# A change to a kernel

A Trainium2 kernel in Tile for eight cores. Each change is traced through the code before it is run; then its result is given, and at the end why.

## The inputs

From the reference program:

~~~python
D_MODEL = 2048
BATCH = 1
SEQ = 1024
DEPTH = 1
CTX_LEN = 256
GRID_W = 64
D_MIX = D_MODEL
D_RWKV = D_MIX // 2
D_POOL = D_MIX - D_RWKV
HEAD_DIM = 64
N_HEADS = D_RWKV // HEAD_DIM
N_DIR = 2
LORA_W = 64
LORA_A = 64
POOL_WINDOWS = (2, 4, 8, 16)
N_POOL_GROUPS = len(POOL_WINDOWS)
POOL_GROUP = D_POOL // N_POOL_GROUPS
N_SHIFT = 3 * D_RWKV + N_DIR * (LORA_W + LORA_A)
O_G_RWKV = N_SHIFT
O_POOL = O_G_RWKV + D_RWKV
O_G_POOL = O_POOL + D_POOL
D_IN = O_G_POOL + D_POOL
RMS_EPS = 1e-6
LNX_EPS = 64e-5
kernel_name = "hybrid_rwkv7_pool_parallel_heads"
_first_inputs = setup_float32
_narrow_inputs = setup_float32
~~~

The reference program's inputs, by name, type and shape, before any split over the cores:

~~~text
x: bfloat16 [1, 1024, 2048]
c: bfloat16 [1, 2048]
ctx: bfloat16 [1, 256, 2048]
c_ctx: bfloat16 [2048]
norm_g: bfloat16 [1, 2048]
w_ada: bfloat16 [1, 2048, 6144]
b_ada: bfloat16 [1, 6144]
w_in: bfloat16 [1, 2048, 6400]
shift_mu: bfloat16 [1, 2, 3328]
w0: bfloat16 [1, 2, 1024]
w_up: bfloat16 [1, 2, 64, 1024]
a0: bfloat16 [1, 2, 1024]
a_up: bfloat16 [1, 2, 64, 1024]
k_k: bfloat16 [1, 1024]
k_a: bfloat16 [1, 1024]
r_k: bfloat16 [1, 16, 64]
lnx_g: bfloat16 [1, 1024]
lnx_b: bfloat16 [1, 1024]
w_pool: bfloat16 [1, 4, 256, 256]
pool_scale: bfloat16 [1, 1024]
w_out: bfloat16 [1, 2048, 2048]
final_g: bfloat16 [2048]
~~~

## The kernel

This version passes the check below. Parts that the changes do not touch are left out, as marked.

~~~python
import numpy as np
import ml_dtypes
from concourse import bass, mybir
BF = mybir.dt.bfloat16
F32 = mybir.dt.float32
ACTF = mybir.ActivationFunctionType
ALU = mybir.AluOpType
NB = ml_dtypes.bfloat16
KAP = float(np.exp(-0.5))
GROUPS = [list(range(8))]
O_LORA = 3072
O_G = 3328
# ... lines 13 to 31 left out
def _consts():
    eye = np.eye(128, dtype=np.float32)
# ... lines 34 to 41 left out
    for d in (0, 1):
        st = up_s if d == 0 else up_s.T
        inc = up_i if d == 0 else up_i.T
# ... lines 45 to 49 left out
    cst = np.concatenate([eye, i64, bd, cm, mask, ones2], 1)
    pools = []
    for w in (2, 4, 8, 16):
# ... lines 53 to 57 left out
        m -= np.eye(64)
        pools.append(np.kron(np.eye(2), m))
    return cst.astype(NB), np.stack(pools).astype(NB).reshape(4 * 128, 128)
C_EYE, C_I64, C_BD, C_CM, C_MASK, C_ON2, C_END = 0, 128, 192, 320, 448, 832, 834
def kernel(tc, ins, outs):
# ... lines 63 to 67 left out
    pid = nc.partition_id()
    from contextlib import ExitStack
    es = ExitStack()
    with es:
        big = es.enter_context(tc.sbuf_pool(name="big", bufs=1))
# ... lines 73 to 84 stand in the diff
                    inst.ins, dep.ins.name, mybir.DependencyInfo(mybir.DependencyClass.Sync, mybir.DependencyReason.DATA), reason="order"
                )
        KB = 1024
        XT = [big.tile([128, 8, 8, 160], BF, name=f"XT{i}", offset=20 * KB * i) for i in range(2)]
        WOFF = {6: 40, 7: 44, 1: 48, 2: 52, 0: 56, 3: 60, 4: 64, 5: 68}
        W = {b: big.tile([128, 16, 128], BF, name=f"W{b}", offset=o * KB) for b, o in WOFF.items() if o < 56}
        def wtile(b):
            W[b] = big.tile([128, 16, 128], BF, name=f"W{b}", offset=WOFF[b] * KB)
        WADA = big.tile([128, 16, 2, 256], BF, name="WADA", offset=72 * KB)
        Z_SCP, Z_DW, Z_PT, Z_AR, Z_WT, Z_RAW = 72 * KB, 87 * KB, 92 * KB, 98 * KB + 512, 118 * KB + 512, 128 * KB + 512
        xo = big.tile([128, 2048], BF, name="xo", offset=Z_AR)
        xc = big.tile([128, 2048], BF, name="xc", offset=Z_AR + 4 * KB)
        xn = big.tile([128, 2048], BF, name="xn", offset=Z_AR + 8 * KB)
        XO = [big.tile([128, 8, 160], BF, name=f"XO{i}", offset=Z_AR + 12 * KB + 2560 * i) for i in range(2)]
        junk = big.tile([128, 2048], BF, name="junk", offset=Z_WT)
        LG = big.tile([128, 8, 2, 160], BF, name="LG", offset=Z_WT + 4 * KB)
        nc.sync.dma_start(out=xo[:], in_=ins["x"][0, :, :])
        nc.sync.dma_start(out=xc[0:32, :], in_=ins["ctx"][0, :, :])
        cst = sb.tile([128, C_END], BF, name="cst")
        nc.scalar.dma_start(out=cst[:], in_=cst_d[:, :])
        eye = cst[:, C_EYE : C_EYE + 128]
        i64 = cst[:, C_I64 : C_I64 + 64]
        bdones = cst[:, C_BD : C_BD + 128]
# ... lines 108 to 131 left out
        bada = sb.tile([2, 3, 256], BF, name="bada")
        nc.scalar.dma_start(
            out=bada[:],
            in_=ins["b_ada"][:, :].rearrange("o (j c) -> o j c", j=3)[:, :, bass.ds(pid * 256, 256)].to_broadcast([2, 3, 256]),
        )
        VT = {}
        def vtrans(vr, n, nm):
            vps = psum([128, 64], "pj", BF)
            nc.tensor.transpose(vps[:, 0:n], vr[0:n, :], eye[0:n, 0:n])
            V = sb.tile([128, 64], F32, name="V" + nm)
            nc.vector.tensor_copy(V[:, 0:n], vps[:, 0:n])
            VT[nm] = V
        def col(name, j=0, n=1):
            nm, b = row[name]
            return VT[nm][:, b + j : b + j + n]
        def wada(j, dst):
            return nc.sync.dma_start(
                out=dst, in_=ins["w_ada"][0, :, bass.ds(pid * 256 + 2048 * j, 256)].rearrange("(k p) c -> p k c", p=128)
            )
        def wload(blk, eng=None):
            off = {1: 1024, 2: 2048, 0: 0, 3: O_G, 4: O_GP}
            if blk >= 6:
                sl = slice(O_LORA + 128 * (blk - 6), O_LORA + 128 * (blk - 5))
            else:
                sl = bass.ds(pid * 128 + off[blk], 128)
            return (eng or nc.sync).dma_start(out=W[blk][:], in_=ins["w_in"][0, :, sl].rearrange("(k p) c -> p k c", p=128))
# ... lines 158 to 164 stand in the diff
        for src, P in ((xo, 128), (xc, 32)):
            ss = tp.tile([128, 1], F32, name="ss", tag="ss")
            nc.scalar.activation(junk[0:P, :], src[0:P, :], ACTF.Square, accum_out=ss[0:P, :])
            nc.vector.tensor_scalar(out=ss[0:P, :], in0=ss[0:P, :], scalar1=1.0 / 2048, scalar2=1e-6, op0=ALU.mult, op1=ALU.add)
            rs = tp.tile([128, 1], F32, name="rs", tag="rs")
            nc.gpsimd.tensor_tensor(out=rs[0:P, :], in0=ss[0:P, :], in1=ph[0:P, 0:1], op=ALU.pow)
            rss.append(rs)
        vr2, n2 = vecs(
            [
                (
                    "mu",
                    ins["shift_mu"][0, :, 0:3072].rearrange("m (j c) -> m j c", j=3)[:, :, bass.ds(pid * 128, 128)],
# ... lines 177 to 192 left out
        xot = []
        for (src, P, dst0), rs in zip(((xo, 128, 0), (xc, 32, 128)), rss):
            nc.vector.tensor_scalar(out=xn[0:P, :], in0=src[0:P, :], scalar1=rs[0:P, :], scalar2=None, op0=ALU.mult)
            for g in range(4):
# ... lines 197 to 200 left out
                eng = nc.vector.tensor_copy if g % 2 == 0 else nc.scalar.copy
# ... lines 202 to 204 left out
        for i, nm in enumerate(("c", "cc")):
# ... lines 206 to 208 left out
            nc.vector.tensor_scalar(out=sg[:], in0=sg[:], scalar1=0.5, scalar2=0.5, op0=ALU.mult, op1=ALU.add)
            nc.vector.tensor_tensor(out=cs[:, :, i], in0=sg[:], in1=cv, op=ALU.mult)
        mo = sb.tile([2, 512], F32, name="mo")
        mps = psum([2, 512], "pj")
        for k in range(16):
            nc.tensor.matmul(mps[:], lhsT=cs[:, k, :], rhs=WADA[:, k, :, :].rearrange("p j c -> p (j c)"), start=(k == 0), stop=(k == 15))
        nc.vector.tensor_tensor(out=mo[:], in0=mps[:], in1=bada[:, 0:2, :].rearrange("p j c -> p (j c)"), op=ALU.add)
        MA = big.tile([2, 8, 512], F32, name="MA", offset=56 * KB)
        with tc.collective(replica_groups=GROUPS, shared_outs=[XT[0][:], MA[:], XT[1][:]], sems=3) as cc:
            i0 = cc.remote_dma_broadcast_einops(XT[0][:], XO[0][:], remote_sem=cc.sems[0], repeat="R p k t -> S p R k t")
            i1 = cc.remote_dma_broadcast_einops(MA[:], mo[:], remote_sem=cc.sems[1], repeat="R p f -> S p R f")
            i2 = cc.remote_dma_broadcast_einops(XT[1][:], XO[1][:], remote_sem=cc.sems[2], repeat="R p k t -> S p R k t")
            cc.wait_inc(cc.sems[0], i0, acquire=[XT[0][:]])
            cc.wait_inc(cc.sems[1], i1, acquire=[MA[:]])
            cc.wait_inc(cc.sems[2], i2, acquire=[XT[1][:]])
        MSC = sb.tile([128, 16, 2], F32, name="MSC")
        MSH = sb.tile([128, 16, 2], F32, name="MSH")
        eye2 = sb.tile([2, 2], F32, name="eye2")
        nc.vector.tensor_copy(eye2[:], eye[0:2, 0:2])
        ngx = sb.tile([128, 8, 4], F32, name="ngx")
        for i in range(2):
            nc.vector.tensor_copy(
                ngx[:].rearrange("p r (b i) -> p r b i", i=2)[:, :, :, i], col("ng", 0, 16).rearrange("p (r b) -> p r b", b=2)
            )
        mtp = psum([128, 8, 2, 2, 2], "pj")
        for r in range(8):
# ... lines 235 to 241 stand in the diff
            scalar=1.0,
            in1=ngx[:],
            op0=ALU.add,
            op1=ALU.mult,
        )
        def modulate(dst, src, k, ctx):
            nc.vector.tensor_scalar(
                out=dst, in0=src, scalar1=MSC[:, k, ctx : ctx + 1], scalar2=MSH[:, k, ctx : ctx + 1], op0=ALU.mult, op1=ALU.add
            )
# ... lines 251 to 265 stand in the diff
        nc.gpsimd.dma_start(out=pm[:], in_=pm_d[bass.ds((pid // 2) * 128, 128), :])
        wup = sb.tile([128, 128], BF, name="wup")
        aup = sb.tile([128, 128], BF, name="aup")
        nc.gpsimd.dma_start(out=wup[:], in_=ins["w_up"][0, :, :, :].rearrange("d r c -> (d r) c"))
        nc.gpsimd.dma_start(out=aup[:], in_=ins["a_up"][0, :, :, :].rearrange("d r c -> (d r) c"))
        vtrans(vr2, n2, "2")
        D = sb.tile([128, 40], F32, name="D")
# ... lines 273 to 278 left out
        def ts(o, i, s1, s2):
            nc.vector.tensor_scalar(out=o, in0=i, scalar1=s1, scalar2=s2, op0=ALU.mult, op1=ALU.add)
# ... lines 281 to 286 left out
        DG = sb.tile([128, 5, 3, 128], BF, name="DG")
        for bi, (nm, j) in enumerate((("r", 0), ("k", 0), ("v", 0), ("l", 0), ("l", 1))):
            m0, m1 = (col("mul", j), col("mul", 2 + j)) if nm == "l" else (col("mu", "rkv".index(nm)), col("mu", 3 + "rkv".index(nm)))
            t = dnew(f"mt{bi}")
            nc.vector.tensor_tensor(out=t, in0=m0, in1=m1, op=ALU.add)
# ... lines 292 to 300 left out
        RAW = {}
        def raw(nm, off):
            t = big.tile([128, 1284], BF, name="raw_" + nm, offset=off)
            for c0 in (0, 257, 258, 1283):
                nc.gpsimd.memset(t[:, c0 : c0 + 1], 0.0)
            RAW[nm] = t
            return t
        def rhs_lat(k, g):
            return XT[k // 8][:, 4 * g : 4 * g + 4, k % 8, 0:128]
        def pmm(p, blk, g, k, tok=None):
            rhs = XT[k // 8][:, :, k % 8, 128:160] if g < 0 else rhs_lat(k, g)
            nc.tensor.matmul(p[:], lhsT=W[blk][:, k, :], rhs=rhs, start=(k == 0), stop=(k == 15))
        def proj(blk, g):
            p = psum([128, 256 if g < 0 else 512], "pj")
            for k in range(16):
                pmm(p, blk, g, k)
            return p
        def raw_out(t, g, p):
            if g < 0:
                nc.scalar.copy(t[:, 1:257], p[:])
            else:
                nc.scalar.copy(t[:, 259 + 512 * g : 259 + 512 * g + 512], p[:])
        SPAN = {-1: (1, 256, 0), 0: (259, 512, 256), 1: (771, 512, 768)}
        def shift(t, bi, g):
            o, nn, _ = SPAN[g]
            p = psum([128, nn], "pj")
# ... lines 327 to 373 stand in the diff
                for c2 in range(2):
                    nc.tensor.transpose(tps[:, c2, :], WPR[:, k, c2 * 128 : (c2 + 1) * 128], eye)
                nc.any.tensor_copy(WPT[:, :, k * 128 : (k + 1) * 128], tps[:])
            for kg in range(4):
                wps = psum([128, 4, 128], "pj")
                for j in range(4):
                    k = kg * 4 + j
                    for c2 in range(2):
                        nc.tensor.matmul(
# ... lines 383 to 395 stand in the diff
        nc.gpsimd.memset(smask[:], 1.0)
        for cix in range(8):
            nc.gpsimd.memset(smask[:, cix * 65 : cix * 65 + 1], 0.0)
        PT = {}
        for nm, dt, z in (("cum", F32, 0), ("sgp", F32, 2080), ("ep", BF, 4160), ("em", BF, 5216)):
            PT[nm] = big.tile([128, 520], dt, name=nm, offset=Z_PT + z)
        def prep(g):
            _, nn, t0 = SPAN[g]
            nch = nn // 64
            c0 = t0 // 64
            def t2(nm, dt=BF, w=None):
                return tp.tile([128, 512 if w is None else w], dt, name=nm, tag=nm, bufs=1)
            ks = t2("ks")
            p = shift(RAW["k"], 1, g)
            nc.scalar.copy(ks[:, 0:nn], p[:])
            p = shift(RAW["v"], 2, g)
            nc.scalar.copy(vs[:, t0 : t0 + nn], p[:])
            if g >= 0:
                rs_ = t2("rs_")
                p = shift(RAW["r"], 0, g)
                nc.scalar.copy(rs_[:, 0:nn], p[:])
            vbp = psum([128, nch, 64], "pj")
            for cix in range(nch):
                cols = slice(t0 + cix * 64, t0 + cix * 64 + 64)
                for h in range(2):
# ... lines 421 to 427 stand in the diff
            nc.vector.tensor_scalar(out=kn[:, 0:nn], in0=ks[:, 0:nn], scalar1=dc("nkk"), scalar2=None, op0=ALU.mult)
            ntk = nn // 128
            np_ = psum([128, 8], "pj")
            for j in range(ntk):
                nc.tensor.matmul(np_[:, 2 * j : 2 * j + 2], lhsT=sq[:, 128 * j : 128 * j + 128], rhs=ones2, start=True, stop=True)
            nf = tp.tile([128, 8], F32, name="nf", tag="nf")
            nc.vector.tensor_scalar(out=nf[:, 0 : 2 * ntk], in0=np_[:, 0 : 2 * ntk], scalar1=1e-24, scalar2=None, op0=ALU.max)
            nr = tp.tile([128, 8], F32, name="nr", tag="nr")
            nc.gpsimd.tensor_tensor(out=nr[:, 0 : 2 * ntk], in0=nf[:, 0 : 2 * ntk], in1=ph[:, 0 : 2 * ntk], op=ALU.pow)
            nrb = tp.tile([128, 8, 64], BF, name="nrb", tag="nrb")
            nc.vector.tensor_copy(nrb[:, 0 : 2 * ntk, :], nr[:, 0 : 2 * ntk].unsqueeze(2).to_broadcast([128, 2 * ntk, 64]))
            rp = psum([128, nn], "pj")
            for j in range(ntk):
                nc.tensor.matmul(
                    rp[:, 128 * j : 128 * j + 128],
                    lhsT=nrb[:, 2 * j : 2 * j + 2, :].rearrange("p a b -> p (a b)"),
                    rhs=eye,
# ... lines 445 to 448 left out
            nc.vector.tensor_tensor(out=kkn[:, 0:nn], in0=rp[:], in1=kn[:, 0:nn], op=ALU.mult)
            kds = []
            for d in range(2):
                zp = psum([128, nn], "pj")
                nc.tensor.matmul(zp[:], lhsT=wup[64 * d : 64 * d + 64, :], rhs=DWT[64 * d : 64 * d + 64, t0 : t0 + nn], start=True, stop=True)
# ... lines 454 to 503 left out
                nc.vector.tensor_scalar(out=na[:, 0:nn], in0=ta[:, 0:nn], scalar1=-0.5, scalar2=-0.5, op0=ALU.mult, op1=ALU.add)
                u = t2("u")
                nc.vector.tensor_scalar(out=u[:, 0:nn], in0=ta[:, 0:nn], scalar1=dc("kah"), scalar2=dc("ka1"), op0=ALU.mult, op1=ALU.add)
                kd = t2(f"kd{d}")
                nc.vector.tensor_tensor(out=kd[:, 0:nn], in0=ks[:, 0:nn], in1=u[:, 0:nn], op=ALU.mult)
                kds.append(kd)
                b_ = t2("b_")
                nc.vector.tensor_tensor(out=b_[:, 0:nn], in0=kkn[:, 0:nn], in1=na[:, 0:nn], op=ALU.mult)
                def v3(t):
                    return t[:, 0:nn].rearrange("p (c e) -> p c e", e=64)
                cs_ = slice(c0, c0 + nch)
                nc.vector.tensor_tensor(out=AR[d][:, cs_, 1, :], in0=v3(kkn), in1=epv[:, :, eo : eo + 64], op=ALU.mult)
                nc.vector.tensor_tensor(out=BK[d][:, cs_, 0, :], in0=v3(b_), in1=emv[:, :, io : io + 64], op=ALU.mult)
                nc.vector.tensor_tensor(out=BK[d][:, cs_, 1, :], in0=v3(kd), in1=emv[:, :, io : io + 64], op=ALU.mult)
                if g >= 0:
                    nc.vector.tensor_tensor(out=AR[d][:, cs_, 0, :], in0=v3(rs_), in1=epv[:, :, io : io + 64], op=ALU.mult)
            if g >= 0:
                kt = t2("kt")
                nc.vector.tensor_tensor(out=kt[:, 0:nn], in0=kds[0][:, 0:nn], in1=kds[1][:, 0:nn], op=ALU.add)
                nc.vector.tensor_tensor(out=rkd[:, t0 - 256 : t0 - 256 + nn], in0=kt[:, 0:nn], in1=rs_[:, 0:nn], op=ALU.mult)
        MIXR = sb.tile([128, 8, 128], BF, name="MIXR")
        MIXP = sb.tile([128, 8, 128], BF, name="MIXP")
        gto = sb.tile([2, 256], F32, name="gto")
        def chunk(i, d):
            return i if d == 0 else (3 - i if i < 4 else 23 - i)
        def vtok(i0):
# ... lines 530 to 556 stand in the diff
                nc.sync.dma_start(out=WO[kk_][:], in_=ins["w_out"][0, kk_ * 128 : kk_ * 128 + 128, :])
        def a2a(src, dst):
            with tc.collective(replica_groups=GROUPS, shared_outs=[dst[:]], sems=1) as cc:
                inc = cc.remote_dma_broadcast_einops(dst[:], src[:], remote_sem=cc.sems[0], rearrange="R p S c -> S p R c")
                cc.wait_inc(cc.sems[0], inc, acquire=[dst[:]])
        mm = nc.tensor.matmul
        m3 = mask.rearrange("p (a b) -> p a b", b=64)
        def unit(i0):
            t4 = tp.tile([128, 2, 2, 4, 64], BF, name="t4", tag="t4", bufs=3)
            par = (i0 // 2) % 2
            for q in range(2):
                i = i0 + q
                for h in range(2):
                    hs = slice(64 * h, 64 * h + 64)
                    p = psum([128, 7, 64], "sc")
                    for d in range(2):
                        c = chunk(i, d)
                        o = p[64 * d : 64 * d + 64]
                        A_, B_, K_ = AR[d][hs, c, 1, :], BK[d][hs, c, 0, :], BK[d][hs, c, 1, :]
                        I_ = i64[hs, :]
# ... lines 577 to 580 left out
                        mm(o[:, 5:7, :], lhsT=A_, rhs=BK[d][hs, c, :, :], start=True, stop=True)
                        mm(o[:, 2, :], lhsT=A_, rhs=I_, start=True, stop=True)
                    nc.vector.tensor_tensor(out=t4[:, h, q, :, :], in0=p[:, 3:7, :], in1=m3[:, 2:6, :], op=ALU.mult)
                    nc.scalar.copy(SCP[:, i, h, :, :], p[:, 0:3, :])
                yield
            def stage(nblk, emit, dst=None):
                res = []
                for r in range(2):
                    p = psum([128, 2, nblk, 64], "nm%d" % r)
# ... lines 590 to 596 stand in the diff
                return res
            def at(res, r, j, q):
                return res[j][64 * r : 64 * r + 64, q]
            def t4v(r, j, q):
                return t4[64 * r : 64 * r + 64, j, q]
# ... lines 602 to 610 left out
            cur = stage(3, e1)
            yield
            def e2(r, j, q, o, cur=cur):
                t = at(cur, r, j, q)
# ... lines 615 to 619 left out
            cur = stage(3, e2)
            yield
# ... lines 622 to 627 left out
            cur = stage(2, e3)
# ... lines 629 to 634 left out
            cur = stage(1, e4)
# ... lines 636 to 642 left out
            cur = stage(4, e5)
# ... lines 644 to 651 left out
            cur = stage(3, e6)
            yield
            for d in range(2):
                p = psum([128, 2, 2, 64], "nm%d" % d)
                for h in range(2):
                    for q in range(2):
                        o = p[64 * h : 64 * h + 64, q]
                        t = at(cur, d, h, q)
                        mm(o[:, 0, :], lhsT=t[:, 2, :], rhs=t[:, 0, :], start=True, stop=True)
                        mm(o[:, 1, :], lhsT=t[:, 1, :], rhs=t[:, 0, :], start=True, stop=True)
                eng = nc.scalar.copy if d == 0 else nc.vector.tensor_copy
                eng(WT[d][:, i0 : i0 + 2, :, :], p[:])
            yield
        YSr = []
        def yscore():
            YS = big.tile([128, 16, 2, 2, 64], BF, name="YS", offset=Z_DW)
            YSr.append(YS)
            for c0 in (8, 12, 4, 16):
                for h in range(2):
                    hs = slice(64 * h, 64 * h + 64)
                    p = psum([128, 4, 2, 64], "sc")
                    for j in range(4):
                        for d in range(2):
                            o = p[64 * d : 64 * d + 64, j]
                            R_ = AR[d][hs, c0 + j, 0, :]
                            mm(o[:, 0, :], lhsT=BK[d][hs, c0 + j, 0, :], rhs=R_, start=True, stop=True)
                            mm(o[:, 1, :], lhsT=BK[d][hs, c0 + j, 1, :], rhs=R_, start=True, stop=True)
                    nc.vector.tensor_tensor(
                        out=YS[:, c0 - 4 : c0, h, :, :],
                        in0=p[:],
                        in1=m3[:, 0:2, :].unsqueeze(1).to_broadcast([128, 4, 2, 64]),
# ... lines 683 to 714 stand in the diff
            def lat(t):
                return t.rearrange("p (q n) -> p q n", q=4)[:, sel, :]
            def q2(t):
                return t.rearrange("p (q n) -> p q n", q=2)
            YS = YSr[0]
            yp = psum([128, 8, 64], "sc")
            for j, c in enumerate(chs):
# ... lines 722 to 732 stand in the diff
            nc.vector.tensor_copy(yb[:], y2)
            sq = tp.tile([128, 512], BF, name="ysq", tag="kd0", bufs=1)
            nc.scalar.activation(sq[:], y2, ACTF.Square)
            np_ = psum([128, 8], "sc")
            for j in range(4):
                mm(np_[:, 2 * j : 2 * j + 2], lhsT=sq[:, 128 * j : 128 * j + 128], rhs=ON2V[:], start=True, stop=True)
            nf = tp.tile([128, 8], F32, name="nf", tag="nf")
            nc.vector.tensor_scalar(out=nf[:], in0=np_[:], scalar1=64e-5, scalar2=None, op0=ALU.add)
            nr = tp.tile([128, 8], F32, name="nr", tag="nr")
            nc.gpsimd.tensor_tensor(out=nr[:], in0=nf[:], in1=ph[:, 0:8], op=ALU.pow)
            yield
            bp = psum([128, 512], "sc")
            mm(bp[:], lhsT=BONW[:], rhs=lat(rkd[:]), start=True, stop=True)
            bo = tp.tile([128, 512], BF, name="bo", tag="u", bufs=1)
            nc.vector.tensor_tensor(out=q2(bo[:]), in0=q2(bp[:]), in1=lat(vs[:, 256:1280]), op=ALU.mult)
            nrb = tp.tile([128, 8, 64], BF, name="nrb", tag="nrb")
            nc.vector.tensor_copy(nrb[:], nr[:].unsqueeze(2).to_broadcast([128, 8, 64]))
            rp = psum([128, 512], "sc")
            for j in range(4):
                mm(rp[:, 128 * j : 128 * j + 128], lhsT=nrb[:, 2 * j : 2 * j + 2, :].rearrange("p a b -> p (a b)"), rhs=eye, start=True, stop=True)
            yn = tp.tile([128, 512], BF, name="yn", tag="kd1", bufs=1)
            nc.vector.tensor_tensor(out=yn[:], in0=rp[:], in1=yb[:], op=ALU.mult)
            yield
            yg = tp.tile([128, 512], BF, name="yg", tag="kkn", bufs=1)
            nc.vector.tensor_scalar(out=yg[:], in0=yn[:], scalar1=col("lnx_g"), scalar2=col("lnx_b"), op0=ALU.mult, op1=ALU.add)
            ys = tp.tile([128, 512], BF, name="ys", tag="b_", bufs=1)
            nc.vector.tensor_tensor(out=ys[:], in0=yg[:], in1=bo[:], op=ALU.add)
            nc.vector.tensor_tensor(
                out=lat(MIXR[:].rearrange("p s t -> p (s t)")),
                in0=q2(ys[:]),
                in1=lat(rowz[:]),
                op=ALU.mult,
            )
            yield
# ... lines 767 to 773 stand in the diff
                            yield
                    th = tp.tile([128, 512], BF, name="gth", tag="gth", bufs=1)
                    nc.scalar.activation(th[:], p[:], ACTF.Tanh, scale=0.5)
# ... lines 777 to 790 stand in the diff
                    out=MIXP[:, 4 * g : 4 * g + 4, :],
                    in0=q[:].rearrange("p (a b) -> p a b", b=128),
                    scalar=col("pool_scale"),
                    in1=gpsil[:, 512 * g : 512 * g + 512].rearrange("p (a b) -> p a b", b=128),
                    op0=ALU.mult,
                    op1=ALU.mult,
                )
                yield
            WADG = big.tile([128, 16, 256], BF, name="WADG", offset=60 * KB)
            wada(2, WADG[:])
            load_wo(range(0, 10))
# ... lines 802 to 848 stand in the diff
            cc.wait_inc(cc.sems[0], inc, acquire=[GTR[:]])
        for _ in post(slice(0, 4, 3), [4, 5, 6, 7, 16, 17, 18, 19]):
            pass
        MX[0] = big.tile([128, 8, 128], BF, name="MX0", offset=Z_WT)
        a2a(MIXR, MX[0])
        GA = big.tile([128, 8, 2048], BF, name="GA", offset=72 * KB)
        fgb = big.tile([128, 2048], BF, name="fgb", offset=Z_WT + 2 * KB)
        nc.scalar.dma_start(out=fgb[:], in_=ins["final_g"][:].unsqueeze(0).to_broadcast([128, 2048]))
        xo2 = big.tile([128, 2048], BF, name="xo2", offset=Z_WT + 6 * KB)
        nc.sync.dma_start(out=xo2[:], in_=ins["x"][0, :, :])
        gtb = big.tile([128, 2048], BF, name="gtb", offset=44 * KB)
        on1 = sb.tile([1, 128], F32, name="on1")
        nc.vector.memset(on1[:], 1.0)
        for kg in range(4):
            p = psum([128, 512], "sc")
            mm(p[:], lhsT=on1[:], rhs=GTR[0:1, 2 * kg : 2 * kg + 2, :], start=True, stop=True)
            nc.scalar.copy(gtb[:, 512 * kg : 512 * kg + 512], p[:])
        yf = big.tile([128, 2048], F32, name="yf", offset=104 * KB)
        for q in range(4):
            p = psum([128, 512], "nm%d" % (q % 2))
            i = 0
            for a in (1, 0):
                for r in range(8):
                    mm(p[:], lhsT=MX[a][:, r, :], rhs=WO[a * 8 + r][:, 512 * q : 512 * q + 512], start=(i == 0), stop=(i == 15))
# ... lines 873 to 883 left out
        with tc.collective(replica_groups=GROUPS, shared_outs=[GA[:]], sems=1) as cc:
            (recv,) = cc.sems
            inc = cc.remote_dma_broadcast_einops(GA[:], yo[:], remote_sem=recv, repeat="R p f -> S p R f")
            cc.wait_inc(recv, inc, acquire=[GA[:]])
        for r in range(8):
            (nc.sync if r % 2 == 0 else nc.scalar).dma_start(out=out[0, r * 128 : (r + 1) * 128, :], in_=GA[:, r, :])
~~~

## The check

Each version is built for the chip and then run in the instruction-level simulator with its race detector on. The run must end, and the outputs must be finite and agree with the reference within bounds. A version can fail by a data race, a semaphore race, a deadlock, NaN or inf, wrong values, a read of memory that it has not written, or a refusal by the build. The simulator fills memory that was never written with NaN and refuses most reads of bytes that still belong to an earlier tile. Tile gives a tile its slot at its first write; tiles of one tag take their slots in the order in which the code first writes them, while other ready work may be reordered; a deadlock over slots is found when the kernel is built.

## Change 1, to the kernel above

~~~diff
--- before.py
+++ after.py
@@ -73,12 +73,12 @@
         sb = es.enter_context(tc.sbuf_pool(name="sb", bufs=1))
         tp = es.enter_context(tc.sbuf_pool(name="tp", bufs=2))
         ps = es.enter_context(tc.psum_pool(name="ps", bufs=2))
-        rot = ["sc", "nm0", "nm1"]
+        rot = ["sc", "nm0", "nm1", "fl", "sc", "nm0", "nm1"]
         def psum(shape, tag, dt=F32):
             if tag == "pj":
                 rot.append(rot.pop(0))
                 tag = rot[-1]
-            return ps.tile(shape, dt, name="ps_" + tag, tag=tag, bufs=2)
+            return ps.tile(shape, dt, name="ps_" + tag, tag=tag, bufs=1 if tag == "fl" else 2)
         def after(inst, *deps):
             for dep in deps:
                 tc.add_manual_dep(
@@ -158,7 +158,6 @@
         wada(1, WADA[:, :, 1, :])
         wada(0, WADA[:, :, 0, :])
         wload(1)
-        wload(2)
         ph = sb.tile([128, 16], F32, name="ph")
         nc.vector.memset(ph[:], -0.5)
         rss = []
@@ -235,7 +234,7 @@
             for j in range(2):
                 for b in range(2):
                     nc.tensor.transpose(mtp[:, r, j, b, :], MA[:, r, j * 256 + b * 128 : j * 256 + b * 128 + 128], eye2[:])
-        nc.vector.tensor_copy(MSH[:].rearrange("p (r b) i -> p r b i", b=2), mtp[:, :, 0, :, :])
+        msh = nc.vector.tensor_copy(MSH[:].rearrange("p (r b) i -> p r b i", b=2), mtp[:, :, 0, :, :])
         nc.vector.scalar_tensor_tensor(
             out=MSC[:].rearrange("p (r b) i -> p r (b i)", b=2),
             in0=mtp[:, :, 1, :, :].rearrange("p r b i -> p r (b i)"),
@@ -251,15 +250,20 @@
         for k in range(16):
             for i, (a, b) in enumerate(((0, 128), (128, 160))):
                 v = XT[k // 8][:, :, k % 8, a:b]
-                modulate(v, v, k, i)
+                if k % 4 == 1:
+                    nc.scalar.activation(v, v, ACTF.Identity, scale=MSC[:, k, i : i + 1], bias=MSH[:, k, i : i + 1])
+                elif k % 4 == 3:
+                    nc.gpsimd.tensor_scalar(
+                        out=v, in0=v, scalar1=MSC[:, k, i : i + 1], scalar2=MSH[:, k, i : i + 1], op0=ALU.mult, op1=ALU.add
+                    )
+                else:
+                    modulate(v, v, k, i)
         for b in (0, 3, 4, 5):
             wtile(b)
-        w6 = wload(6)
-        after(w6, *xot)
+        after(wload(2), msh)
+        wload(6)
         wload(7)
         wload(0)
-        wload(3)
-        wload(4)
         wpl = sb.tile([128, 2, 128], BF, name="wpl")
         nc.gpsimd.dma_start(out=wpl[:], in_=ins["w_pool"][0, 0, :, :].rearrange("(k p) c -> p k c", p=128))
         pm = sb.tile([128, 128], BF, name="pm")
@@ -327,47 +331,13 @@
             for q, dlt in enumerate((0, -1, 1)):
                 nc.tensor.matmul(p[:], lhsT=DG[:, bi, q, :], rhs=t[:, o + dlt : o + dlt + nn], start=(q == 0), stop=(q == 2))
             return p
-        for n_, nm in enumerate("rkv"):
-            raw(nm, Z_RAW + 2592 * n_)
-        for n_ in range(2):
-            raw(f"l{n_}", Z_PT + 2592 * n_)
-        firsts = [(1, -1), (2, -1), (1, 0), (2, 0)]
-        fps = [psum([128, 256 if g < 0 else 512], "pj") for _, g in firsts]
-        for k in range(16):
-            for (blk, g), p in zip(firsts, fps):
-                pmm(p, blk, g, k)
-        for (blk, g), p in zip(firsts, fps):
-            raw_out(RAW["rkv"[blk]], g, p)
-        LO = sb.tile([128, 2, 160], BF, name="LO")
-        lps = psum([128, 2, 160], "pj")
-        for j in range(2):
-            for k in range(16):
-                nc.tensor.matmul(
-                    lps[:, j, :], lhsT=W[6 + j][:, k, :], rhs=XT[k // 8][:, bass.ds(pid, 1), k % 8, :], start=(k == 0), stop=(k == 15)
-                )
-        nc.vector.tensor_copy(LO[:], lps[:])
-        with tc.collective(replica_groups=GROUPS, shared_outs=[LG[:]], sems=1) as cc:
-            inc = cc.remote_dma_broadcast_einops(LG[:], LO[:], remote_sem=cc.sems[0], repeat="R p j t -> S p R j t")
-            cc.wait_inc(cc.sems[0], inc, acquire=[LG[:]])
-        for blk, g in ((0, 0), (1, 1), (2, 1), (0, 1)):
-            raw_out(RAW["rkv"[blk]], g, proj(blk, g))
-        for j in range(2):
-            t = RAW[f"l{j}"]
-            nc.gpsimd.tensor_copy(t[:, 1:257].rearrange("p (r t) -> p r t", r=8), LG[:, :, j, 128:160])
-            (nc.scalar.copy if j else nc.vector.tensor_copy)(t[:, 259:1283].rearrange("p (r t) -> p r t", r=8), LG[:, :, j, 0:128])
-        DWT = big.tile([128, 1280], BF, name="DWT", offset=Z_DW)
-        DAT = big.tile([128, 1280], BF, name="DAT", offset=Z_DW + 2560)
-        for g in (-1, 0, 1):
-            _, nn, t0 = SPAN[g]
-            p = shift(RAW["l0"], 3, g)
-            nc.scalar.activation(DWT[:, t0 : t0 + nn], p[:], ACTF.Tanh)
-            p = shift(RAW["l1"], 4, g)
-            nc.scalar.copy(DAT[:, t0 : t0 + nn], p[:])
         def pool_fold():
             WPR = big.tile([128, 16, 256], BF, name="WPR", offset=72 * KB)
             nc.sync.dma_start(
                 out=WPR[:], in_=ins["w_in"][0, :, bass.ds((pid // 2) * 256 + O_P, 256)].rearrange("(k p) c -> p k c", p=128)
             )
+            wload(3)
+            wload(4)
             WPT = big.tile([128, 2, 2048], BF, name="WPT", offset=Z_WT)
             for k in range(16):
                 tps = psum([128, 2, 128], "pj", BF)
@@ -383,13 +353,54 @@
                             wps[:, j, :], lhsT=WPT[:, c2, k * 128 : (k + 1) * 128], rhs=wpl[:, c2, :], start=(c2 == 0), stop=(c2 == 1)
                         )
                 nc.any.tensor_copy(W[5][:, kg * 4 : kg * 4 + 4, :], wps[:])
+        for n_, nm in enumerate("rkv"):
+            raw(nm, Z_RAW + 2592 * n_)
+        for n_ in range(2):
+            raw(f"l{n_}", Z_PT + 2592 * n_)
+        firsts = [(1, -1), (1, 0), (1, 1)]
+        fps = [psum([128, 256 if g < 0 else 512], "pj") for _, g in firsts]
+        for k in range(16):
+            for (blk, g), p in zip(firsts, fps):
+                pmm(p, blk, g, k)
+        for (blk, g), p in zip(firsts, fps):
+            raw_out(RAW["rkv"[blk]], g, p)
+        raw_out(RAW["v"], -1, proj(2, -1))
+        LO = sb.tile([128, 2, 160], BF, name="LO")
+        lps = psum([128, 2, 160], "pj")
+        for j in range(2):
+            for k in range(16):
+                nc.tensor.matmul(
+                    lps[:, j, :], lhsT=W[6 + j][:, k, :], rhs=XT[k // 8][:, bass.ds(pid, 1), k % 8, :], start=(k == 0), stop=(k == 15)
+                )
+        nc.vector.tensor_copy(LO[:], lps[:])
+        with tc.collective(replica_groups=GROUPS, shared_outs=[LG[:]], sems=1) as cc:
+            inc = cc.remote_dma_broadcast_einops(LG[:], LO[:], remote_sem=cc.sems[0], repeat="R p j t -> S p R j t")
+            cc.wait_inc(cc.sems[0], inc, acquire=[LG[:]])
+        for blk, g in ((2, 0), (0, 0)):
+            raw_out(RAW["rkv"[blk]], g, proj(blk, g))
+        pool_fold()
+        for j in range(2):
+            t = RAW[f"l{j}"]
+            nc.gpsimd.tensor_copy(t[:, 1:257].rearrange("p (r t) -> p r t", r=8), LG[:, :, j, 128:160])
+            (nc.scalar.copy if j else nc.vector.tensor_copy)(t[:, 259:1283].rearrange("p (r t) -> p r t", r=8), LG[:, :, j, 0:128])
+        DWT = big.tile([128, 1280], BF, name="DWT", offset=Z_DW)
+        DAT = big.tile([128, 1280], BF, name="DAT", offset=Z_DW + 2560)
+        for g in (-1, 0, 1):
+            _, nn, t0 = SPAN[g]
+            p = shift(RAW["l0"], 3, g)
+            nc.scalar.activation(DWT[:, t0 : t0 + nn], p[:], ACTF.Tanh)
+            p = shift(RAW["l1"], 4, g)
+            nc.scalar.copy(DAT[:, t0 : t0 + nn], p[:])
         AR = [big.tile([128, 20, 2, 64], BF, name=f"AR{d}", offset=Z_AR + 5 * d * KB) for d in range(2)]
         BK = [big.tile([128, 20, 2, 64], BF, name=f"BK{d}", offset=Z_AR + (10 + 5 * d) * KB) for d in range(2)]
         for d in range(2):
             nc.gpsimd.memset(AR[d][:, 0:4, 0, :], 0.0)
         DEC = sb.tile([128, 20, 2], F32, name="DEC")
-        VB = sb.tile([128, 20, 64], BF, name="VB")
-        VA = sb.tile([128, 20, 128], BF, name="VA")
+        MD = sb.tile([128, 20, 2, 2], F32, name="MD")
+        VB = sb.tile([128, 20, 2, 64], BF, name="VB")
+        nc.gpsimd.memset(VB[:], 0.0)
+        VA = sb.tile([128, 16, 2, 2, 64], BF, name="VA")
+        nc.gpsimd.memset(VA[:], 0.0)
         vs = sb.tile([128, 1280], BF, name="vs")
         rkd = sb.tile([128, 1024], BF, name="rkd")
         smask = sb.tile([128, 520], BF, name="smask")
@@ -421,7 +432,8 @@
                     nc.tensor.matmul(
                         vbp[64 * h : 64 * h + 64, cix, :], lhsT=vs[:, cols], rhs=cmat[:, 64 * h : 64 * h + 64], start=True, stop=True
                     )
-            nc.scalar.copy(VB[:, c0 : c0 + nch, :], vbp[:])
+            nc.scalar.copy(VB[0:64, c0 : c0 + nch, 0, :], vbp[0:64])
+            nc.vector.tensor_copy(VB[64:128, c0 : c0 + nch, 1, :], vbp[64:128])
             sq = t2("b_")
             nc.scalar.activation(sq[:, 0:nn], ks[:, 0:nn], ACTF.Square, scale=col("k_k"))
             kn = t2("kt")
@@ -530,27 +542,21 @@
             p = psum([128, 4, 128], "pj")
             for j in range(4):
                 for d in range(2):
-                    t0 = (i0 + j) * 64
+                    t0 = chunk(i0 + j, d) * 64
                     nc.tensor.matmul(p[64 * d : 64 * d + 64, j, :], lhsT=vs[:, t0 : t0 + 64], rhs=cmat, start=True, stop=True)
-            nc.scalar.copy(VA[:, i0 : i0 + 4, :], p[:])
-        prep(-1)
-        vtok(0)
-        prep(0)
-        pool_fold()
-        prep(1)
-        for i0 in range(4, 20, 4):
-            vtok(i0)
+            for d in range(2):
+                ds_ = slice(64 * d, 64 * d + 64)
+                (nc.vector.tensor_copy if d else nc.scalar.copy)(VA[ds_, i0 % 16 : i0 % 16 + 4, :, d, :], p[ds_].rearrange("p i (h v) -> p i h v", h=2))
         SCP = big.tile([128, 20, 2, 3, 64], BF, name="SCP", offset=Z_SCP)
         WT = [big.tile([128, 20, 2, 64], BF, name=f"WT{d}", offset=Z_WT + 5 * d * KB) for d in range(2)]
-        S_ = big.tile([128, 20, 2, 64], BF, name="S_", offset=53 * KB)
         SBD = big.tile([128, 16, 2, 2, 64], BF, name="SBD", offset=40 * KB)
-        UB = big.tile([128, 20, 2, 64], BF, name="UB", offset=48 * KB)
-        MX = [None, big.tile([128, 8, 128], BF, name="MX1", offset=58 * KB)]
-        nc.gpsimd.memset(S_[:, 0, :, :], 0.0)
-        nc.gpsimd.memset(SBD[:], 0.0)
+        UB = big.tile([128, 16, 2, 2, 64], BF, name="UB", offset=48 * KB)
+        MX = [None, big.tile([128, 8, 128], BF, name="MX1", offset=96 * KB)]
+        nc.gpsimd.memset(SBD[:, 0], 0.0)
+        nc.gpsimd.memset(UB[:], 0.0)
         WO = {}
         def load_wo(rng):
-            woffs = [4 * i for i in range(10)] + [60, 64, 68, 128.5, 132.5, 136.5]
+            woffs = [4 * i for i in range(10)] + [60, 64, 68, 56, 128.5, 132.5]
             for n in rng:
                 kk_ = (n + 8) % 16
                 WO[kk_] = big.tile([128, 2048], BF, name=f"WO{kk_}", offset=int(woffs[n] * KB))
@@ -590,7 +596,7 @@
                     for j in range(2):
                         for q in range(2):
                             emit(r, j, q, p[64 * j : 64 * j + 64, q])
-                    t = tp.tile([128, 2, 4, 64], BF, name="nl%d" % r, tag="nl%d" % r, bufs=5)
+                    t = tp.tile([128, 2, 4, 64], BF, name="nl%d" % r, tag="nl%d" % r, bufs=4)
                     eng = nc.scalar.copy if r == 0 else nc.vector.tensor_copy
                     eng(t[:, :, 0:nblk, :], p[:])
                     res.append(t)
@@ -683,32 +689,32 @@
                         op=ALU.mult,
                     )
                     yield
+        def f2(t):
+            return t.rearrange("p a b -> p (a b)")
         def step(i):
-            st = ps.tile([128, 2, 512], F32, name="ps_st", tag="st", bufs=1)
-            for h in range(2):
-                hs = slice(64 * h, 64 * h + 64)
-                for d in range(2):
-                    o = st[64 * d : 64 * d + 64, h, 0:64]
-                    mm(o, lhsT=WT[d][hs, i, 1, :], rhs=VB[hs, chunk(i, d), :], start=True, stop=False)
-                    mm(o, lhsT=WT[d][hs, i, 0, :], rhs=S_[hs, i, d, :], start=False, stop=True)
-            nc.scalar.copy(UB[0:64, chunk(i, 0), :, :], st[0:64, :, 0:64])
-            nc.vector.tensor_copy(UB[64:128, chunk(i, 1), :, :], st[64:128, :, 0:64])
-            if i >= 4:
-                for h in range(2):
-                    hs = slice(64 * h, 64 * h + 64)
-                    nc.gpsimd.tensor_copy(SBD[hs, i - 4, :, h, :], S_[hs, i, :, :])
+            st = ps.tile([128, 2, 128], F32, name="ps_st", tag="st", bufs=1)
+            for d in range(2):
+                o = st[64 * d : 64 * d + 64, 0, :]
+                mm(o, lhsT=WT[d][:, i, 1, :], rhs=f2(VB[:, chunk(i, d)]), start=True, stop=False)
+                mm(o, lhsT=WT[d][:, i, 0, :], rhs=f2(SBD[:, i % 16, d]), start=False, stop=True)
+            for d in range(2):
+                ds_ = slice(64 * d, 64 * d + 64)
+                eng = nc.vector.tensor_copy if d else nc.scalar.copy
+                eng(UB[ds_, i % 16, :, d, :], st[ds_, 0, :].rearrange("p (h v) -> p h v", h=2))
             yield
             if i == 19:
                 return
-            for d in range(2):
-                ds_ = slice(64 * d, 64 * d + 64)
-                mm(st[:, d, 64:128], lhsT=eye, rhs=S_[:, i, d, :], start=True, stop=False)
-                for h in range(2):
-                    o = st[64 * h : 64 * h + 64, d, 64:128]
-                    mm(o, lhsT=SCP[ds_, i, h, 0, :], rhs=VA[ds_, chunk(i, d), 64 * h : 64 * h + 64], start=False, stop=False)
-                    mm(o, lhsT=SCP[ds_, i, h, 1, :], rhs=UB[ds_, chunk(i, d), h, :], start=False, stop=True)
+            for h in range(2):
+                mm(st[:, 1, :], lhsT=eye, rhs=SBD[:, i % 16, :, h, :], start=(h == 0), stop=False)
+            for h in range(2):
+                mm(st[64 * h : 64 * h + 64, 1, :], lhsT=SCP[:, i, h, 0, :], rhs=f2(VA[:, i % 16, h]), start=False, stop=False)
+            for h in range(2):
+                mm(st[64 * h : 64 * h + 64, 1, :], lhsT=SCP[:, i, h, 1, :], rhs=f2(UB[:, i % 16, h]), start=False, stop=True)
             nc.vector.tensor_tensor(
-                out=S_[:, i + 1, :, :], in0=st[:, :, 64:128], in1=DEC[:, i, :].unsqueeze(2).to_broadcast([128, 2, 64]), op=ALU.mult
+                out=SBD[:, (i + 1) % 16],
+                in0=st[:, 1, :].rearrange("p (d v) -> p d v", d=2).unsqueeze(2).to_broadcast([128, 2, 2, 64]),
+                in1=MD[:, i].unsqueeze(3).to_broadcast([128, 2, 2, 64]),
+                op=ALU.mult,
             )
             yield
         def post(sel, chs):
@@ -722,11 +728,12 @@
                 sl = (c, 23 - c)
                 for d in range(2):
                     i = sl[d]
-                    mm(yp[:, j, :], lhsT=SBD[:, i - 4, d, :, :].rearrange("p a b -> p (a b)"), rhs=AR[d][:, c, 0, :], start=(d == 0), stop=False)
+                    mm(yp[:, j, :], lhsT=SBD[:, i % 16, d, :, :].rearrange("p a b -> p (a b)"), rhs=AR[d][:, c, 0, :], start=(d == 0), stop=False)
                 for h in range(2):
                     o = yp[64 * h : 64 * h + 64, j, :]
-                    mm(o, lhsT=VA[:, c, 64 * h : 64 * h + 64], rhs=YS[:, c - 4, h, 1, :], start=False, stop=False)
-                    mm(o, lhsT=UB[:, c, h, :], rhs=YS[:, c - 4, h, 0, :], start=False, stop=True)
+                    for d in range(2):
+                        mm(o, lhsT=VA[:, sl[d] % 16, h, d, :], rhs=YS[:, c - 4, h, 1, :], start=False, stop=False)
+                        mm(o, lhsT=UB[:, sl[d] % 16, h, d, :], rhs=YS[:, c - 4, h, 0, :], start=False, stop=(d == 1))
             yield
             y2 = yp[:].rearrange("p a b -> p (a b)")
             yb = tp.tile([128, 512], BF, name="yb", tag="ks", bufs=1)
@@ -767,7 +774,7 @@
         def filler():
             for g in range(2):
                 for blk, dst in ((3, rowz), (4, gpsil)):
-                    p = psum([128, 512], "sc")
+                    p = psum([128, 512], "fl")
                     for k in range(16):
                         pmm(p, blk, g, k)
                         if k % 4 == 3:
@@ -777,14 +784,15 @@
                     sg_ = tp.tile([128, 512], BF, name="gs", tag="gs", bufs=1)
                     nc.vector.tensor_scalar(out=sg_[:], in0=th[:], scalar1=0.5, scalar2=0.5, op0=ALU.mult, op1=ALU.add)
                     nc.vector.tensor_tensor(out=dst[:, 512 * g : 512 * g + 512], in0=p[:], in1=sg_[:], op=ALU.mult)
-                p = psum([128, 4, 128], "sc")
+                p = psum([128, 4, 128], "fl")
                 for j in range(4):
                     for k in range(16):
                         mm(p[:, j, :], lhsT=XT[k // 8][:, 4 * g + j, k % 8, 0:128], rhs=W[5][:, k, :], start=(k == 0), stop=(k == 15))
-                    yield
+                        if k % 8 == 7:
+                            yield
                 yt = tp.tile([128, 4, 128], BF, name="yt", tag="gth", bufs=1)
                 nc.scalar.copy(yt[:], p[:])
-                q = psum([128, 512], "sc")
+                q = psum([128, 512], "fl")
                 for j in range(4):
                     mm(q[:, 128 * j : 128 * j + 128], lhsT=yt[:, j, :], rhs=pm[:], start=True, stop=True)
                 nc.vector.scalar_tensor_tensor(
@@ -802,47 +810,60 @@
             a2a(MIXP, MX[1])
             for _ in range(4):
                 yield
-            gps = psum([2, 256], "sc")
+            gps = psum([2, 256], "fl")
             for k in range(16):
                 mm(gps[:], lhsT=cs[:, k, :], rhs=WADG[:, k, :], start=(k == 0), stop=(k == 15))
             nc.vector.tensor_tensor(out=gto[:], in0=gps[:], in1=bada[:, 2, :], op=ALU.add)
             load_wo(range(10, 16))
             yield
-        pend = [unit(i0) for i0 in range(0, 20, 2)]
-        started = 0
-        act = []
-        si = 0
-        curstep = None
-        extra = [yscore()]
-        fill = [filler()]
         ready = set()
-        while pend or act or si < 20 or curstep or extra or fill:
-            if pend and (len(act) == 0 or (len(act) < 3 and act[-1][2] >= 3)):
-                act.append([pend.pop(0), 2 * started, 0])
-                started += 1
-            for u in list(act):
-                try:
-                    next(u[0])
-                    u[2] += 1
-                except StopIteration:
-                    act.remove(u)
-                    ready.update((u[1], u[1] + 1))
-            if curstep is None and si < 20 and si in ready:
-                if si == 16:
-                    extra.append(post(slice(1, 3), list(range(8, 16))))
-                curstep = step(si)
-                si += 1
-            if curstep is not None:
-                try:
-                    next(curstep)
-                except StopIteration:
-                    curstep = None
-            for lst in (extra, fill):
-                if lst:
+        st_ = {"i": 0, "cur": None}
+        def drive(pend, last, extra, fill):
+            act = []
+            while pend or act or st_["i"] < last or st_["cur"] or extra or fill:
+                if pend and (len(act) == 0 or (len(act) < 3 and act[-1][2] >= 3)):
+                    i0 = pend.pop(0)
+                    act.append([unit(i0), i0, 0])
+                for u in list(act):
                     try:
-                        next(lst[0])
+                        next(u[0])
+                        u[2] += 1
                     except StopIteration:
-                        lst.pop(0)
+                        act.remove(u)
+                        ready.update((u[1], u[1] + 1))
+                if st_["cur"] is None and st_["i"] < last and st_["i"] in ready:
+                    if st_["i"] == 16:
+                        extra.append(post(slice(1, 3), list(range(8, 16))))
+                    st_["cur"] = step(st_["i"])
+                    st_["i"] += 1
+                if st_["cur"] is not None:
+                    try:
+                        next(st_["cur"])
+                    except StopIteration:
+                        st_["cur"] = None
+                for lst in (extra, fill):
+                    if lst:
+                        try:
+                            next(lst[0])
+                        except StopIteration:
+                            lst.pop(0)
+        def mdec(a, b):
+            for h in range(2):
+                nc.gpsimd.tensor_tensor(
+                    out=MD[:, a:b, :, h], in0=DEC[:, a:b, :], in1=bdones[:, 64 * h : 64 * h + 1].unsqueeze(1).to_broadcast([128, b - a, 2]), op=ALU.mult
+                )
+        prep(-1)
+        vtok(0)
+        mdec(0, 4)
+        raw_out(RAW["v"], 1, proj(2, 1))
+        prep(0)
+        raw_out(RAW["r"], 1, proj(0, 1))
+        drive([0, 2], 4, [], [])
+        prep(1)
+        mdec(4, 20)
+        for i0 in range(4, 20, 4):
+            vtok(i0)
+        drive(list(range(4, 20, 2)), 20, [yscore()], [filler()])
         GTR = big.tile([2, 8, 256], F32, name="GTR", offset=Z_AR + 10 * KB)
         with tc.collective(replica_groups=GROUPS, shared_outs=[GTR[:]], sems=1) as cc:
             inc = cc.remote_dma_broadcast_einops(GTR[:], gto[:], remote_sem=cc.sems[0], repeat="R p f -> S p R f")
~~~

### Trace

1. Hunks in order.
- `rot` gains "fl" with bufs=1.
- `wload(2)` moves behind `msh`; the `after(w6, *xot)` edge goes.
- Modulation is split over ScalarE, GpSimd and VectorE, in place on XT.
- `wload(3)` and `wload(4)` move into `pool_fold`, which now runs before the LG reads.
- `firsts` becomes k at g=-1, 0, 1; some projections are postponed.
- MD is new; VB and VA are larger, with zeroed off-blocks.
- `S_` goes; SBD carries the state; UB and MX1 change place; `woffs` changes; the nl tags go from 5 to 4 bufs.
- `step` and `post` use full 128-row operands; `st` shrinks.
- The filler uses "fl". The driver becomes `drive`, called twice, with `prep`, `proj` and `vtok` interleaved.

2. PSUM banks. Before: sc, nm0 and nm1 take 2 each, and `st` [128,2,512] F32 is 4 KiB, two banks: 8 in all. After: 6, plus `st` [128,2,128] F32 at 1 KiB (one bank), plus fl (one bank): 8. It fits. Three `fps` take three successive entries of `rot`; fl appears once in seven, so no tag is asked for more live tiles than it has.

3. Modulation. `nc.scalar.activation(v, v, ACTF.Identity, scale=MSC[...], bias=MSH[...])` computes scale*in+bias, with [128,1] pointers that this engine accepts. The GpSimd form touches SBUF only. MSC and MSH are written from `mtp` beforehand. `after(wload(2), msh)` receives two instructions. W2 is at 52..56 KB and MA starts at 56, so the move concerns only time.

4. Space. VB 5120 against 2560, VA 8192 against 5120, MD 320: +5952 bytes. The nl tags lose 2 x 1024 = 2048. The highest printed end of `big` falls from 140.5 to 136.5 KB, 4096 less. Net -192 bytes.

5. Overlaps. Does WPT (118.5..126.5 KB) destroy LG (122.5..127.5 KB), which is read after `pool_fold()`? WPT gets its place at its first write, once LG's accessors, the later copies into RAW l0/l1 included, are done. Those copies need LG and already allocated RAW tiles, nothing from `pool_fold`, so they can be scheduled ahead and no cycle forms.
The same question stands for UB, 16*2*2*64*2 = 8192 bytes at 48..56 KB, over W1 and W2: `nc.gpsimd.memset(UB[:], 0.0)` comes before `proj(2, 1)` in the code. That projection needs W2, XT and a PSUM tile, none of which waits for UB; the memset can simply come later. First use of UB is in `drive`. MX1 at 96..98 KB lies over ep/em, dead after prep(1), and past YS, which ends at 95 KB. GA covers MX1 but is filled only after the last matmuls on it.

6. `step`, i=0. `o = st[64d.., 0, :]` gets WT[d][:,0,1,:] against VB's (h v) row block; VB is zero off the diagonal by its memset and written by the two vbp copies. Then WT against SBD[:,0,d], zeroed by `nc.gpsimd.memset(SBD[:, 0], 0.0)`. `start=True` for each d covers only its two quadrants. The second half starts once over all 128 partitions with `eye` at h=0; this clears the whole bank's bits, but the first group is already closed and the UB copies share the bank, so they are ordered against it. Summing SBD over h yields the old S. The output [128,2,2,64] times MD, which is DEC masked by `bdones`, restores the block form.
Middle trip, i=15: it writes SBD slot 0, wholly. i=18 writes slot 3; i=19 returns. So i=4..19 remain available to `post` in slots 4..15 and 0..3. UB and VA use i%16 alike; `vtok(16)` reuses VA 0..3 after the first `drive` finished steps 0..3. In `post`, `sl[1]`=23-c holds chunk c for d=1, as `chunk` gives. These agree.

7. MD. `mdec(0, 4)` follows prep(-1), whose chunks 0..3 serve steps 0..3 for both directions. `mdec(4, 20)` follows prep(1). The DEC writes are left out; steps before the change read the same DEC index.

8. The interleaved projections. `shift` reads `t[:, o + dlt : o + dlt + nn]` for dlt 0, -1, 1. For g=0, SPAN gives o=259, nn=512, so dlt=1 reads columns 260..771 inclusive. Who writes column 771? `raw` clears only 0, 257, 258 and 1283. `raw_out` at g=0 writes 259..770; at g=1 it writes 771..1282. So each of k, v and r needs its g=1 projection before prep(0).
- k: (1,1) is in `firsts`. Met.
- v: `raw_out(RAW["v"], 1, proj(2, 1))` stands before `prep(0)`. Met.
- r: the early loop is now `((2, 0), (0, 0))`, and `raw_out(RAW["r"], 1, proj(0, 1))` stands after `prep(0)`.

prep(0) has g >= 0 and runs `p = shift(RAW["r"], 0, g)`. Its third matmul reads column 771 of RAW r before any write of it.

9. Can reordering rescue this? The later `raw_out` writes bytes that the shift reads earlier in the code; the tracked write-after-read edge keeps it behind. Could column 771 hold finite bytes from an earlier tile? RAW r begins at 128.5 KB. Printed earlier tiles end lower: LG at 127.5 KB, WPT at 126.5, junk at 122.5. WO14, at 128.5 KB, is loaded only later. Thus the column holds the fill, NaN.

10. Consequence. The moving operand's last column is NaN on 128 partitions; DG[:,0,2,:] multiplies it, and output column 511 of `p` is NaN. `nc.scalar.copy(rs_[:, 0:nn], p[:])` carries it into rs_, then into AR[d][..., 0, :] at chunk 11, last token, and into `rkd`. yscore and `post` on chunk 11 carry it to MIXR and the output. prep(1) does not mend it: its dlt=-1 reads column 770, and it rewrites only chunks 12..19.

11. prep(-1) stays inside columns 0..257 and skips r, so the first meeting is prep(0). The `drive` loops end: the first after units 0 and 2 and steps 0..3, the second after all remaining steps.

12. Weighing. The postponed r projection is certain on every schedule; the overlap orders of step 5 are only possible troubles, and no cycle was found. The fault is a read of an unwritten column, which the simulator has filled with NaN and which lies in a properly allocated tile. The expected first symptom is therefore a NaN from the shift matmul in prep(0), with a report of an unwritten read as the nearest alternative.

Verdict before the run: it produces NaN or inf (chance of passing: 4 in 100).

### Result

The version read memory that it had not written, or went out of bounds.

~~~text
concourse.bass_interp.WorkerFailure: Worker process crashed during simulation: 1 (exit code 1), 2 (exit code 1), 3 (exit code 1), 4 (exit code 1), 5 (exit code 1), 6 (exit code 1), 7 (exit code 1), 8 (exit code 1)
Worker 1 raised RuntimeError: Attempt to read data for sbuf tensor raw_r_389 (id: 54) accessed memory that's partially uninitialized
(The other workers' errors are in this exception's `raised`, and on stderr.)
~~~

## Trying a fix

Step 8 found this fault. The tensor `raw_r_389` in worker 1's message is RAW r: `prep(0)` reads its columns up to 771, and column 771 is written only by `raw_out(RAW["r"], 1, proj(0, 1))`, which the change placed after `prep(0)`. That call must precede it.

~~~diff
--- before.py
+++ after.py
@@ -857,6 +857,6 @@
         mdec(0, 4)
         raw_out(RAW["v"], 1, proj(2, 1))
+        raw_out(RAW["r"], 1, proj(0, 1))
         prep(0)
-        raw_out(RAW["r"], 1, proj(0, 1))
         drive([0, 2], 4, [], [])
         prep(1)
~~~

With the call moved up, columns 259 to 1282 of RAW r are written before `prep(0)` reads 258 to 771; k and v already meet this. Space and PSUM counts stay the same, and only the entries of `rot` used in `prep(0)` shift by one. The remaining risk is a fault hidden so far in the rewritten `step`, `post` or `drive`, though their slots, zeroed blocks and indices agree on recount. A pass is likely. Chance of passing: 86 in 100.

The patched version passed the check.

The pass confirms that the late r projection was the only fault the check finds here; the patched version was not run on a chip. The patch cures the fault. Besides the order that the read needs, it only moves the turn of one PSUM tile: the r projection now takes its entry of `rot` ahead of `prep(0)`, so its own entry changes too, not only those used in `prep(0)`. It gives up one postponement, that of the r projection behind `prep(0)`; the other moved projections and the rest of the change stay. No other printed place needs mending. The new `step`, `post` and `drive` passed only together with the rest, so no hunk is proven alone.

## Why change 1 failed

The deciding rule comes from the code, one column of look-ahead across the block edge, and from the check's refusal of unwritten reads: a write that stands later in the code cannot feed an earlier read. Before the change both latent blocks of k, v and r were filled ahead of any `prep`.

On a chip the output would be wrong too (inferred, not run): column 771 would hold leftover bytes, so r of chunk 11's last token, and with it `AR` and `rkd`, would be wrong. `prep(1)` rewrites only chunks 12 to 19.

The trace in hindsight. Step 8 decided it, with the right tile, column and line order.

Step 12 is false in "The expected first symptom is therefore a NaN from the shift matmul": the simulator refused the read itself, which the step held only as "the nearest alternative". The NaN path of step 10 was therefore never reached.

Step 9 is false in "WO14, at 128.5 KB": `woffs[14]` is 128.5, but `kk_ = (n + 8) % 16` makes that tile WO6. Its point, a later load, stands.

Step 1 is false in "UB and MX1 change place": UB stays at `offset=48 * KB` and only grows, from 5120 to 8192 bytes, while MX1 moves from 58 to 96 KB. Nothing in the verdict rests on it.

Since simulation began, the build found no cycle, which settles step 5's doubt about LG, WPT, UB and W2. Step 7 rested on left-out DEC writes; the pass of the patched version bears out its placing of the two `mdec` calls.

To carry over. When a blocked projection is postponed past a consumer that reads beyond its own block, compute the first and last columns the consumer reads, and check for each of the parallel tensors that every block owning a column in that range is written before it in the code.
